# A change to a kernel

A Trainium2 kernel in Tile for eight cores. Each change is traced through the code before it is run; then its result is given, and at the end why.

## The inputs

From the reference program:

~~~python
D_MODEL = 2048
BATCH = 1
SEQ = 256
DEPTH = 1
GRID_W = 64
CTX_LEN = 256
N_HEADS_ATTN = 16
HEAD_DIM = 64
D_ATTN = N_HEADS_ATTN * HEAD_DIM
D_MIX = D_MODEL
D_CONV = D_MIX - D_ATTN
N_CONV_GROUPS = 16
CONV_WIDTH = 3
WIN_H = 8
WIN_W = 16
ROW_BLOCK = 2
D_FF = 5632
ROPE_BASE = 10000.0
EPS = 1e-6
N_MOD = 9
SPLITS = (D_ATTN, 2 * D_ATTN, 3 * D_ATTN, 3 * D_ATTN + D_CONV, 3 * D_ATTN + 2 * D_CONV)
D_IN = 3 * D_ATTN + 3 * D_CONV
kernel_name = "hybrid_na_shortconv_macaron_dit_layer"
_drawn_inputs = setup_float32
def setup_float32(seed: int = 0) -> dict:
    key = jax.random.key(0)
    ks = jax.random.split(key, 24)
    f32 = jnp.float32
    L, D = DEPTH, D_MODEL
    def nrm(k, shape, s):
        return jax.random.normal(k, shape, f32) * s
    def gain(k, shape):
        return 1.0 + 0.05 * jax.random.normal(k, shape, f32)
    return {
        "x": nrm(ks[0], (BATCH, SEQ, D), 1.0),
        "c": nrm(ks[1], (BATCH, D), 1.0),
        "ctx": nrm(ks[2], (BATCH, CTX_LEN, D), 1.0),
        "c_ctx": nrm(ks[3], (D,), 1.0),
        "w_ada": nrm(ks[4], (L, D, N_MOD * D), 0.5 * D ** -0.5),
        "b_ada": nrm(ks[5], (L, N_MOD * D), 0.02),
        "ff1_norm": gain(ks[6], (L, D)),
        "ff1_w_in": nrm(ks[7], (L, D, 2 * D_FF), D ** -0.5),
        "ff1_w_out": nrm(ks[8], (L, D_FF, D), D_FF ** -0.5),
        "mix_norm": gain(ks[9], (L, D)),
        "w_in": nrm(ks[10], (L, D, D_IN), D ** -0.5),
        "q_norm": gain(ks[11], (L, HEAD_DIM)),
        "k_norm": gain(ks[12], (L, HEAD_DIM)),
        "rpb": nrm(ks[13], (L, N_HEADS_ATTN, 2 * WIN_H - 1, 2 * WIN_W - 1), 0.1),
        "conv_w": nrm(ks[14], (L, CONV_WIDTH, D_CONV), CONV_WIDTH ** -0.5),
        "conv_b": nrm(ks[15], (L, D_CONV), 0.02),
        "out_norm_attn": gain(ks[16], (L, D_ATTN)),
        "out_norm_conv": gain(ks[17], (L, D_CONV)),
        "w_out": nrm(ks[18], (L, D_MIX, D), D_MIX ** -0.5),
        "ff2_norm": gain(ks[19], (L, D)),
        "ff2_w_in": nrm(ks[20], (L, D, 2 * D_FF), D ** -0.5),
        "ff2_w_out": nrm(ks[21], (L, D_FF, D), D_FF ** -0.5),
    }
def setup_float32(seed=0):
    import zlib
    import numpy as np
    out = dict(_drawn_inputs(seed))
    spreads = {}
    factors = {'ff1_norm': 7.116,
     'mix_norm': 2.911,
     'q_norm': 8.0,
     'k_norm': 8.0,
     'rpb': 40.716,
     'conv_b': 64.0,
     'out_norm_attn': 25.79,
     'out_norm_conv': 25.75,
     'ff2_norm': 8.0}
    for name, (base, spread) in spreads.items():
        noise = np.random.default_rng([zlib.crc32(name.encode()), seed]).standard_normal(out[name].shape)
        drawn = base * np.exp(spread * noise) if base else spread * noise
        out[name] = __import__('jax').numpy.asarray(drawn.astype(out[name].dtype))
    for name, factor in factors.items():
        out[name] = (out[name] * factor).astype(out[name].dtype)
    return out
def setup_inputs():
    return {k: jnp.asarray(v).astype(jnp.bfloat16) for k, v in setup_float32(0).items()}
~~~

## The kernel

This version passes the check below. Parts that the changes do not touch are left out, as marked.

~~~python
import numpy as np
import ml_dtypes
import concourse.bass as bass
import concourse.tile as tile
from concourse import mybir
BF = mybir.dt.bfloat16
F32 = mybir.dt.float32
F16 = mybir.dt.float16
HS = 2.0 ** -6
ALU = mybir.AluOpType
ACT = mybir.ActivationFunctionType
AX = mybir.AxisListType
# ... lines 13 to 49 left out
def kernel(tc, ins, outs):
# ... lines 51 to 57 left out
    with (
        tc.sbuf_pool(name="cst", bufs=1) as cp,
        tc.sbuf_pool(name="wts", bufs=1) as wp,
# ... lines 61 to 63 left out
    ):
# ... lines 65 to 68 left out
        def PS(shape, dt=F32, bank=None):
            b = rot[nbank[0] % len(rot)] if bank is None else bank
            nbank[0] += bank is None
            return pp.tile(shape, dt, name=f"bank{b}", tag=f"bank{b}")
        hist = []
        DEPTH = [4]
        def bulk(out, in_, depth=None, after=None):
            depth = depth or DEPTH[0]
            i = nc.sync.dma_start(out=out, in_=in_)
            if len(hist) >= depth:
                tc.add_manual_dep(i.ins, hist[-depth].ins.name, SYNC, reason="throttle")
            if after is not None:
                tc.add_manual_dep(i.ins, after.ins.name, SYNC, reason="throttle")
            hist.append(i)
            return i
# ... lines 84 to 86 left out
        pid = nc.sync.partition_id()
# ... lines 88 to 100 left out
        wada = ins["w_ada"][0].rearrange("(p k) c -> p k c", k=16)
        ada_sb = {}
        ADA_SLOT = {1: "wq0", 0: "wq1", 4: "wm0", 3: "wm1", 2: "wm2", 5: "ada", 7: ("ffin9", "ffin11", "ffin13", "ffin15"), 6: ("ffin8", "ffin10", "ffin12", "ffin14"), 8: "ada"}
        def load_ada(j, after=None):
            if isinstance(ADA_SLOT[j], tuple):
                ada_sb[j] = [wp.tile([128, 4, 256], BF, name=f"ada{j}_{q}", tag=t) for q, t in enumerate(ADA_SLOT[j])]
                for q, t in enumerate(ada_sb[j]):
                    bulk(t[:], wada[:, q * 4:(q + 1) * 4, bass.ds(pid * 256 + j * 2048, 256)])
                return
            t = wp.tile([128, 16, 256], BF, name=f"ada{j}", tag=ADA_SLOT[j])
            for hf in range(2):
                bulk(t[:, hf * 8:(hf + 1) * 8, :], wada[:, hf * 8:(hf + 1) * 8, bass.ds(pid * 256 + j * 2048, 256)], after=after)
                after = None
            ada_sb[j] = t
        load_ada(1)
        for cc in range(2):
            nc.sync.dma_start(out=par[12 + 9 * cc:21 + 9 * cc, :], in_=bav[:, bass.ds(pid * 2 + cc, 1), :].rearrange("j c q -> j (c q)"))
        load_ada(0)
        def load_brow(j, tag):
            brow[j] = T([1, 256], BF, f"brow{j}", tag=tag)
            return nc.sync.dma_start(out=brow[j][:], in_=ins["b_ada"][:, bass.ds(pid * 256 + j * 2048, 256)])
# ... lines 122 to 129 left out
        def load_ffin(v, nm, ks, ts, after=None):
            for k in ks:
                t = wp.tile([128, 2, 704], BF, name=f"{nm}{k}", tag=f"ffin{k}")
                bulk(t[:], v[:, k, :, bass.ds(pid * 704, 704)], after=after)
                after = None
# ... lines 135 to 137 left out
        w1o = [wp.tile([128, 2, 2048], BF, name=f"w1o{i}", tag=f"wq{i}") for i in (2,)]
# ... lines 139 to 146 left out
        for nm, v in (("d", HS * HS * EPS), ("h", 64 * EPS), ("o", EPS)):
# ... lines 148 to 181 left out
        def norm_b(xT, i, t):
            t16 = t[:].bitcast(F16)
            for g in range(2):
                ps = PS([128, 8, 128], F16)
# ... lines 186 to 188 left out
                (nc.vector.tensor_copy if g else nc.scalar.copy)((xT[g][:, :, i * 128:(i + 1) * 128] if isinstance(xT, list) else xT[:, g * 8:(g + 1) * 8, i * 128:(i + 1) * 128]), ps[:])
# ... lines 190 to 199 left out
        pps = PS([128, 32], BF)
        nc.tensor.transpose(pps[:, :30], par[:30, :], ident[:30, :30])
        pt = T([128, 32], F32, "pt", pool=cp)
        nc.vector.tensor_copy(pt[:, :30], pps[:, :30])
        pb1 = T([128, 18], F32, "pb1", pool=cp)
        nc.vector.tensor_scalar(pb1[:], pt[:, 12:30], 1.0, None, ALU.add)
        def ada_mm(j, bank=None, hs=(0, 1), ps=None):
            ps = PS([128, 2, 2], F32, bank) if ps is None else ps
            for h in hs:
                for k in range(16):
                    nc.tensor.matmul(ps[:, h, :], lhsT=ada_sb[j][:, k, h * 128:(h + 1) * 128], rhs=csv[:, k, :], start=(k == 0), stop=(k == 15))
            return ps
        class AdaVec:
            def __init__(self, j, tags, nv=1):
                self.j, self.k, self.n = j, 0, nv
                self.acc = [T([128, 256], F32, f"acc{a}{j}", tag=tags[a]) for a in range(2)]
                self.out = [T([128, 256], F16, f"accx{a}") for a in range(2)]
            def step(self, n):
                for i in range(self.k, self.k + n):
                    k, v, a = (i, 0, i % 2) if self.n == 1 else (i // 2, i % 2, i % 2)
                    w = ada_sb[self.j]
                    w = w[k // 4][:, k % 4, :] if isinstance(w, list) else w[:, k, :]
                    c = csf[:, k, v:v + 1]
                    dst = self.out[a] if i >= 16 * self.n - 2 else self.acc[a]
                    if i < 2:
                        nc.vector.tensor_scalar(dst[:], w, c, None, ALU.mult)
# ... lines 226 to 233 stand in the diff
                    for v, outs in enumerate(sets):
                        for a, o in enumerate(outs):
                            nc.tensor.matmul(ps[:, h, v:v + c], lhsT=o[:, h * 128:(h + 1) * 128], rhs=ones[:, 0:c], start=(a == 0), stop=(a == len(outs) - 1))
                return ps
            def row(self, *a, **kw):
                return sum_row(self.j, [o[:] for o in self.out], *a, **kw)
        def sum_row(j, outs, name, dt, mul, tag=None, bank=None):
            ps = PS([128, 256], F32, bank)
            for a, o in enumerate(outs):
                nc.tensor.matmul(ps[:], lhsT=ones[:], rhs=o, start=(a == 0), stop=False)
            nc.tensor.matmul(ps[:], lhsT=ones[0:1, :], rhs=brow[j][:], start=False, stop=True)
            o = T([128, 256], dt, name, tag=tag)
            nc.scalar.activation(o[:], ps[:], ACT.Copy, scale=mul)
            return o
        class AdaProd(AdaVec):
            def __init__(self, j, tags, nv=1, pool=ap, outs=("tb1", "rbc")):
                self.j, self.k, self.n, self.sums = j, 0, nv, []
                self.m = 32 // len(tags) // 2
                self.pr = [T([128, self.m, 256], F16, f"pr{j}{a}", tag=t, pool=pool) for a, t in enumerate(tags)]
                self.out = [T([128, 256], F16, f"accy{a}", tag=outs[a]) for a in range(nv)]
            def step(self, n):
                for i in range(self.k, self.k + n):
                    (v, k), m = divmod(i, 16), self.m
                    w = ada_sb[self.j]
                    w = w[k // 4][:, k % 4, :] if isinstance(w, list) else w[:, k, :]
                    nc.scalar.activation(self.pr[k // m][:, k % m, :], w, ACT.Copy, scale=csf[:, k, v:v + 1])
                    if k % m == m - 1:
                        self.sums += [(v, k // m, h) for h in (4, 2, 1) if 2 * h <= m] + ([(v, k // m, 0)] if k >= m else [])
                self.k += n
            def add(self, n=1):
                for _ in range(min(n, len(self.sums))):
                    v, q, h = self.sums.pop(0)
                    p, o = self.pr[q], self.out[v]
                    if h == 0:
                        nc.vector.tensor_tensor(o[:], o[:], p[:, 0, :], ALU.add)
                    elif h == 1:
                        nc.vector.tensor_tensor(p[:, 0, :] if q else o[:], p[:, 0, :], p[:, 1, :], ALU.add)
                    else:
                        nc.vector.tensor_tensor(p[:, 0:h, :], p[:, 0:h, :], p[:, h:2 * h, :], ALU.add)
        def bias2(j, b=None):
            src = (pt[:, 12:30] if b is None else b[:]).rearrange("p (c j) -> p j c", c=2)[:, j]
            return src.unsqueeze(2).to_broadcast([128, 2, 2])
# ... lines 276 to 282 stand in the diff
            else:
                nc.vector.tensor_tensor(dst, t[:], g, ALU.mult)
        def ada_shift(j, dst, bank=None):
            ps = ada_mm(j, bank)
            return nc.vector.tensor_tensor(dst, ps[:], bias2(j), ALU.add)
        def ada_gate(j, dst, mul):
            ps = ada_mm(j)
            nc.vector.tensor_tensor(dst, ps[:], bias2(j), ALU.add)
            if mul != 1.0:
                nc.vector.tensor_scalar(dst, dst, mul, None, ALU.mult)
        def ag(out, in_, pat, stream=None, extra=()):
            pairs = [(out, in_, pat)] + list(extra)
            with tc.collective(replica_groups=GROUPS, shared_outs=[o for o, _, _ in pairs], sems=1, stream=stream) as cc:
                (recv,) = cc.sems
                n = 0
                for o, i, p in pairs:
                    n += cc.remote_dma_broadcast_einops(o, i, remote_sem=recv, repeat=p, sizes={"a": 4, "p": 16} if "(a p)" in p else None)
                cc.wait_inc(recv, n, acquire=[o for o, _, _ in pairs])
        def ag2(out, in_, out2, in2, mid=None):
            with tc.collective(replica_groups=GROUPS, shared_outs=[out, out2], sems=2) as cc:
                r0, r1 = cc.sems
                n0 = cc.remote_dma_broadcast_einops(out, in_, remote_sem=r0, repeat="R p f -> S p R f")
                if mid:
# ... lines 306 to 314 left out
        def keep_warm(n):
            ps = PS([128, 512], F32)
# ... lines 317 to 322 left out
        ada_scale(1, 0, m1s[:, :, 0:2])
# ... lines 324 to 343 left out
        def swiglu(dst, s, lo, hi):
            nc.vector.scalar_tensor_tensor(dst[0:64], lo, HS, s[0:64], ALU.mult, ALU.mult)
            if hi is not None:
                nc.vector.scalar_tensor_tensor(dst[64:128], hi, HS, s[64:128], ALU.mult, ALU.mult)
        nbank[0] = 0
        banks = [PS([128, 512], F32) for _ in range(6)]
# ... lines 350 to 352 left out
        load_ffin(w1v, "w1_", range(3, 8), w1, after=m1_here)
        ct = [T([128, 2048], BF, f"ct{i}", tag=f"rcv{i}") for i in range(2)]
        bulk(ct[0][:], ins["ctx"][0, 0:128, :])
        load_ffin(w1v, "w1_", range(8, 9), w1)
        bulk(ct[1][:], ins["ctx"][0, 128:256, :])
# ... lines 358 to 369 left out
        for qt in range(2):
            for h in range(2):
                for a in range(2):
                    off = h * 465 + (7 - (2 * qt + 1 - a)) * 31 + 15 - 63
                    src = bass.AP(rp[:].tensor, off, [[1, 64], [31, 4], [1, 64]])
# ... lines 375 to 377 left out
        nc.sync.dma_start(out=xs[:], in_=ins["x"][0].rearrange("(t p) c -> p t c", p=128)[:, :, bass.ds(pid * 256, 256)])
        nc.sync.dma_start(out=csd[:], in_=ins["ctx"][0].rearrange("(t p) c -> p t c", p=128)[:, :, bass.ds(pid * 256, 256)])
        load_ada(2)
        load_ada(3)
        load_ada(4)
        w1o = [wp.tile([128, 2, 2048], BF, name=f"w1o{i}", tag=f"wq{i}") for i in range(2)] + w1o
        for k in range(6):
            n = 128 if k < 5 else 64
            bulk(w1o[k // 2][:n, k % 2, :], ins["ff1_w_out"][0, k * 128:k * 128 + n, :])
        wo = wp.tile([128, 16, 256], BF, name="wo", tag="wo")
        wov = ins["w_out"][0].rearrange("(k p) c -> p k c", p=128)
        wmix = [wp.tile([128, 16, 2, 128], BF, name=f"wmix{i}", tag=f"wm{i}") for i in range(3)]
        wmv = ins["w_in"][0].rearrange("(k p) (s c) -> p k s c", p=128, s=6)
        load_ada(5)
        for hf in range(2):
            bulk(wo[:, hf * 8:(hf + 1) * 8, :], wov[:, hf * 8:(hf + 1) * 8, bass.ds(pid * 256, 256)])
        def load_mix(i, pieces=range(8), after=None):
            for p in pieces:
                k, s = p % 4 * 4, p // 4
                bulk(wmix[i][:, k:k + 4, s, :], wmv[:, k:k + 4, 2 * i + s, bass.ds(pid * 128, 128)], after=after)
                after = None
        load_mix(0)
        for k in range(16):
            if k in (10, 13):
# ... lines 402 to 406 left out
                if i == 1:
# ... lines 408 to 410 left out
                    a2.step(5)
# ... lines 412 to 424 left out
        a3 = AdaProd(3, ("tok0", "tok1"), 2)
        a2.step(5)
        a3.step(6)
        class FFIn:
            def __init__(self, w, h, n, nm):
                self.w, self.h, self.n, self.nm = w, h, n, nm
                ps = PS([128, n], F32)
# ... lines 432 to 435 left out
            def pair(self, i, dst, dst5):
                n = self.n
                ps = PS([128, 2, n], F32)
# ... lines 439 to 450 left out
        for i in range(5):
            ffc.pair(i, hidc[:, i, :], hidc[:, 5, :])
            if i == 1:
                ada_scale(4, 2, g2[:], HS)
            a3.step((10, 9, 7, 0, 0)[i])
            for _ in range((8, 8, 6, 0, 0)[i]):
                a2.step(1)
# ... lines 458 to 461 left out
        def mods_done():
            nc.vector.tensor_scalar(gate1[:], a2.cols()[:], 0.5 / HS, None, ALU.mult)
            nc.vector.scalar_tensor_tensor(gate1[:], bias2(2), 0.5 / HS, gate1[:], ALU.mult, ALU.add)
            nc.vector.tensor_tensor(s2[:], a3.cols()[:], bias2(3), ALU.add)
            shx.shift(s2[:, :, 0])
            shc.shift(s2[:, :, 1])
        t5, p5 = ada_sb[5], ada_sb[5][:].bitcast(F16)
# ... lines 469 to 473 left out
        load_ada(7)
        load_ada(6)
# ... lines 476 to 479 left out
        class FF2In:
            def __init__(self, w, h, n, nm):
                self.w, self.h, self.n, self.nm = w, h, n, nm
                self.ps0 = PS([128, n + 1], F32)
# ... lines 484 to 495 left out
            def pair(self, i, ks, ps=None):
                n = self.n
                ps = PS([128, 2, n + 1], F32) if ps is None else ps
# ... lines 499 to 515 left out
        def shard_T(src, nm):
            o = T([128, 2, 256], F32, nm)
            ps = PS([128, 2, 256], BF)
# ... lines 519 to 531 left out
        nc.vector.tensor_scalar(cgb[:, 0:1], pt[:, 7:8], 1.0 / HS, None, ALU.mult)
# ... lines 533 to 540 left out
        def ff1_out_part(hid, half, snd, Ss):
            for S in Ss:
                d = S * 2 + half
                ps = PS([128, 256], F32)
# ... lines 545 to 556 left out
        def stats_col(dst, srcs, n, bank=None, copy=None):
            m = n // 128
            ps = PS([128, m], F32, bank)
# ... lines 560 to 563 left out
        def rstd_cols(r8, m, nm):
            r = T([128, m], F32, f"rc{nm}")
            nc.vector.tensor_reduce(r[:], r8.rearrange("p r m -> p m r"), AX.X, ALU.add)
            rsqrt(r[:], r[:], HS * HS / D, HS * HS * EPS, [128, m], f"c{nm}")
# ... lines 568 to 573 left out
        def bcast_diags(dst, dg, bank=None):
            ps = PS([128, len(dg), 128], F32, bank)
# ... lines 576 to 581 left out
        class Share:
            def __init__(self, n, nm):
# ... lines 584 to 586 left out
                if nm == "c":
                    self.hf = [T([128, 8, n + 2], F16, f"full{nm}{h}", tag=("cnTa", "cnTb")[h]) for h in range(2)]
                    self.h = lambda k: self.hf[k % 2][:, k // 2, :]
# ... lines 590 to 602 left out
            def stats(self, copy=None, bank=None):
                return stats_col(self.col[:], [self.sq[:, 0, :], self.sq[:, 1, :]], self.n, bank, copy=copy)
            def ap(self, h=None):
                if h is None:
                    return self.full[:].rearrange("p r h f -> p r (h f)"), self.xb[:].rearrange("p h f -> p (h f)")
                return self.hf[h][:], self.xb[:, h, :]
# ... lines 609 to 611 left out
            nc.vector.tensor_tensor(bias[:, qt], bias[:, qt], mask.unsqueeze(1).to_broadcast([128, 2, 256]), ALU.add)
        GA = "R p f -> S p R f"
        A2 = "R p S f -> S p R f"
        x1 = xTs
        x1c = cTs
        shx = Share(256, "x")
        shc = Share(256, "c")
        rx = [T([128, 8, 256], F16, f"rcvx{h}", tag=f"rcv{h}") for h in range(2)]
        rc = [T([128, 8, 256], F16, f"rcvc{h}", tag=f"tok{h}") for h in range(2)]
        cx = tc.collective(replica_groups=GROUPS, sems=9,
                           shared_outs=[t[:] for t in rx + rc] + [shx.full[:], shx.r8[:], shc.hf[0][:], shc.hf[1][:], shc.r8[:]])
        cc = cx.__enter__()
        sm = cc.sems
        LO, HI = range(4), range(4, 8)
        last = [None]
        def send(hid, half, rcv, sem, mid={}):
            snd = T([128, 8, 256], F16, f"snd{half}")
            for S in range(8):
                last[0] = ff1_out_part(hid, half, snd, range(S, S + 1))
                if S in mid:
                    mid[S]()
            return cc.remote_dma_broadcast_einops(rcv[half][:], snd[:], remote_sem=sem, rearrange=A2)
        grow = []
        def row5():
            return sum_row(5, [p5[:, a, :] for a in range(2)], "grow", F16, 1.0)
        a7 = AdaVec(7, ("ta0", "tb0"))
        a6 = AdaProd(6, ("ffin1", "ffin3", "ffin5", "ffin7"), pool=wp)
        def a67(n7, n6, d=0):
            a7.step(n7)
            a6.step(n6)
            a6.add(d)
        n = send(hidx, 0, rx, sm[0], {0: mods_done, 3: lambda: a67(1, 0), 4: lambda: a67(1, 0), 5: lambda: a67(1, 1), 6: lambda: a67(1, 1), 7: lambda: a67(1, 1)})
        cc.wait_inc(sm[0], n, acquire=[rx[0][:]])
        n = send(hidx, 1, rx, sm[1], {S: lambda: a67(1, 1) for S in range(8)})
        resid(x1[:, 0, :], rx[0], xTs[:, 0, :], gate1[:, 0, 0:1])
        shx.half(0, x1[:, 0, :], g2[:, 0, 0:1])
        cc.wait_inc(sm[1], n, acquire=[rx[1][:]])
        def x_res():
            resid(x1[:, 1, :], rx[1], xTs[:, 1, :], gate1[:, 1, 0:1])
            shx.half(1, x1[:, 1, :], g2[:, 1, 0:1])
            o, i = shx.ap()
            return cc.remote_dma_broadcast_einops(o, i, remote_sem=sm[2], repeat=GA)
        nx = []
        g3 = T([128, 2, 2], F32, "g3")
        s3 = T([128, 2, 2], F32, "s3")
        nc0 = send(hidc, 0, rc, sm[4], {0: lambda: a67(1, 1), 1: lambda: a67(1, 1), 2: lambda: (a67(1, 1), grow.append(row5())),
                                        3: lambda: nx.append(x_res()), 4: lambda: a67(0, 1), 5: lambda: a67(0, 1), 6: lambda: a67(0, 0, 3), 7: lambda: a67(0, 0, 3)})
        load_mix(1, range(3, 6), after=last[0])
        hmx = shx.h
        snd = T([128, 8, 256], F16, "snd1")
        ff1_out_part(hidc, 1, snd, range(1))
        shx.stats()
        nx.append(cc.remote_dma_broadcast_einops(shx.r8[:], shx.col[:], remote_sem=sm[3], repeat=GA))
        cc.wait_inc(sm[2], nx[0], acquire=[shx.full[:]])
        cc.wait_inc(sm[3], nx[1], acquire=[shx.r8[:]])
        for S in range(1, 8):
            snd_last = ff1_out_part(hidc, 1, snd, range(S, S + 1))
            if S < 4:
                a6.add(2)
        nc1 = cc.remote_dma_broadcast_einops(rc[1][:], snd[:], remote_sem=sm[5], rearrange=A2)
        cc.wait_inc(sm[4], nc0, acquire=[rc[0][:]])
        def core_sum(r8, m, nm):
            r = T([128, m], F32, f"cs{nm}")
            last[0] = nc.vector.tensor_reduce(r[:], r8.rearrange("p r m -> p m r"), AX.X, ALU.add)
            return r
        rcx = core_sum(shx.r8[:], 2, "x")
        load_mix(1, range(6, 8), after=last[0])
        ars(rcx[:], rcx[:], HS * HS / D, "d")
# ... lines 680 to 683 left out
        def proj(s, h, ks=range(16), ps=None, bank=None):
            ks, ks0 = list(ks), 0
            ps = PS([128, 257], F32, bank) if ps is None else ps
# ... lines 687 to 689 left out
        def scaled(ps, rb, nm, tag):
            b = T([128, 1], F32, f"b{nm}")
            if nm == "c1":
                nc.vector.tensor_scalar(b[:], ps[:, 256:257], HS, None, ALU.mult)
# ... lines 694 to 705 left out
        def head_ss(sq, bank):
            ps = PS([128, 256], F32, bank)
# ... lines 708 to 713 left out
        def head_rot_mm(g, bank):
            ps = PS([128, 256], F32, bank)
# ... lines 716 to 725 left out
        def v_T(ps, rb, nm, tag, t0):
# ... lines 727 to 732 left out
            def fin(bank):
                pv = PS([128, 2, 128], BF, bank)
                for tt in range(2):
                    nc.tensor.transpose(pv[:, tt, :], vb[:, tt * 128:(tt + 1) * 128], ident)
                return lambda: nc.scalar.copy(vv[:, t0:t0 + 2, :], pv[:])
            return fin
        BB = [rot[(nbank[0] + i) % 8] for i in range(8)]
        conv1 = proj(4, hmx, bank=BB[0])
        dgx = [T([128, 128], F32, f"dg{j}") for j in range(2)]
        def dgj(j):
            return lambda: nc.vector.tensor_scalar(dgx[j][:], eyf[:], rcx[:, j:j + 1], None, ALU.mult)
        resid(x1c[:, 0, :], rc[0], cTs[:, 0, :], gate1[:, 0, 1:2], [dgj(0), dgj(1)])
        i = shc.half(0, x1c[:, 0, :], g2[:, 0, 1:2])
        load_ffin(w2v, "w2_", (0,), w2, after=i)
        o, i = shc.ap(0)
        nh0 = cc.remote_dma_broadcast_einops(o, i, remote_sem=sm[6], repeat=GA)
        cc.wait_inc(sm[5], nc1, acquire=[rc[1][:]])
        conv2 = proj(5, hmx, range(8), bank=BB[1])
        bcast_diags(rbx[:].rearrange("p (a b) -> p a b", a=2), dgx, BB[2])
        proj(5, hmx, range(8, 16), conv2)
        resid(x1c[:, 1, :], rc[1], cTs[:, 1, :], gate1[:, 1, 1:2])
        i = shc.half(1, x1c[:, 1, :], g2[:, 1, 1:2])
        load_ffin(w2v, "w2_", range(2, 16, 2), w2, after=i)
# ... lines 756 to 763 stand in the diff
        cc.wait_inc(sm[6], nh0, acquire=[shc.hf[0][:]])
        cc.wait_inc(sm[7], nh1, acquire=[shc.hf[1][:]])
        cc.wait_inc(sm[8], n2, acquire=[shc.r8[:]])
# ... lines 767 to 772 stand in the diff
        cvf = [T([128, 8, 128], BF, f"cvf{t}", tag=("snd0", "cTs")[t]) for t in range(2)]
        cvs = [T([128, 128], BF, f"cvs{t}") for t in range(2)]
        c8 = T([128, 8, 2], F32, "c8")
        ccol = T([128, 2], F32, "ccol")
        csq = T([128, 256], BF, "csq")
        af = [T([128, 8, 128], BF, f"af{qt}", tag=f"rcv{qt}") for qt in range(2)]
        a8 = [T([128, 8, 1], F32, f"a8{qt}") for qt in range(2)]
        acol = [T([128, 1], F32, f"acol{qt}") for qt in range(2)]
        ff0 = [T([128, 8, 130], F16, f"fullf0{h}", tag=("tok0", "snd1")[h]) for h in range(2)]
        xb0 = [T([128, 130], F16, f"xbf0{h}") for h in range(2)]
        ff1 = T([128, 8, 2, 130], F16, "fullf1", tag="tok1")
        xb1 = T([128, 2, 130], F16, "xbf1")
        f8 = [T([128, 16, 1], F32, "r8f0"), T([128, 8, 1], F32, "r8f1")]
        fcol = [T([128, 2], F32, "colf0"), T([128, 1], F32, "colf1")]
        cx = tc.collective(replica_groups=GROUPS, sems=9, shared_outs=[c8[:], ff1[:]] + [t[:] for t in cvf + af + a8 + ff0 + f8])
        cc = cx.__enter__()
        sm = cc.sems
        def gather(pairs, sem):
            return sum(cc.remote_dma_broadcast_einops(o, i, remote_sem=sem, repeat=GA) for o, i in pairs)
        def gate_wo(q):
            nc.gpsimd.tensor_tensor(wo[:, q * 4:q * 4 + 4, :], wo[:, q * 4:q * 4 + 4, :], grow[0][:].unsqueeze(1).to_broadcast([128, 4, 256]), ALU.mult)
        for q in range(4):
            gate_wo(q)
        c1t, c1b = scaled(conv1, rbx[:], "c1", "sil1")
        c2t, c2b = scaled(conv2, rbx[:], "c2", "tc0")
        nc.scalar.activation(c1t[:], c1t[:], ACT.Identity, bias=c1b[:], scale=HS)
        gq, sqq = head_a(qp, rbx[:], 0, "q", "ta0", F16)
        kp = proj(1, hmx, range(8), bank=BB[4])
        prq = head_rot_mm(gq, BB[5])
        ssq = head_ss(sqq, BB[6])
# ... lines 803 to 808 left out
        ars(rcc[:], rcc[:], HS * HS / D, "d")
# ... lines 810 to 813 left out
        kcp = proj(1, hmc, range(0, 16, 2), bank=BB[7])
        x1t = [[T([128, 128], F32, "x1t0", tag="csd"), T([128, 128], F32, "x1t1", tag="xbc")], [T([128, 256], F32, "x1t2", tag="xbx")]]
        pxt = PS([128, 2, 256], F32, BB[5])
# ... lines 817 to 819 left out
        prk = head_rot_mm(gk, BB[0])
        ssk = head_ss(sqk, BB[1])
# ... lines 822 to 825 left out
        rbc = T([128, 256], F32, "rbc")
        bcast_diags(rbc[:].rearrange("p (a b) -> p a b", a=2), dgc, BB[2])
        proj(1, hmc, range(1, 16, 2), kcp)
        rk = head_sqrt(ssk, "k", "tc1")
        t1k = rot_a(gk, "tb1")
        t2k = rot_b(prk, "s51")
        nc.vector.tensor_tensor(t1k[:], t1k[:], t2k[:], ALU.add)
        nc.vector.tensor_tensor(kT[:, 0:256], t1k[:], rk[:], ALU.mult)
        gc, sqc_ = head_a(kcp, rbc[:], 1, "kc", "sil0", F32)
        UNITS = [(qt, h) for qt in range(2) for h in range(2)]
        SB = [BB[5], BB[6], BB[0], BB[3]]
        scb = {u: PS([128, 512], F32, SB[i]) for i, u in enumerate(UNITS)}
        def qk(u, lo):
            qt, h = u
            hp = slice(h * 64, (h + 1) * 64)
            ks = slice(lo * 256, (lo + 1) * 256)
            nc.tensor.matmul(scb[u][:, ks], lhsT=qT[hp, qt * 128:(qt + 1) * 128], rhs=kT[hp, ks], start=False, stop=True, skip_group_check=True)
        mx = T([128, 2, 4], F32, "mx")
        nm = T([128, 4], F32, "nm")
        def lmax(i):
            nc.vector.tensor_reduce(mx[:, 0, i:i + 1], scb[UNITS[i]][:, 0:256], AX.X, ALU.max, negate=True)
        for i, u in enumerate(UNITS):
            nc.tensor.matmul(scb[u][:, 0:256], lhsT=anti, rhs=bias[:, u[0], u[1], :], start=True, stop=False, skip_group_check=True)
# ... lines 849 to 854 stand in the diff
        nc.scalar.activation(warm[:], rkc[:, 0:1], ACT.Exp, scale=0.0)
        for i in range(3):
            lmax(i)
        nc.vector.tensor_tensor(kT[:, 256:512], gc[:], rkc[:], ALU.mult)
        lmax(3)
        for u in UNITS:
            qk(u, 1)
        proj(2, hmx, range(10, 16), vp)
        ypc = PS([128, 256], F32, BB[2])
        for i in range(3):
            nc.tensor.matmul(ypc[:], lhsT=tap[i], rhs=zp[:, i:i + 256], start=(i == 0), stop=(i == 2))
        vcp = proj(2, hmc, bank=BB[4])
        yc = T([128, 256], F32, "yc")
        ycg = T([128, 256], F32, "ycg", tag="tb0")
        prt = [T([128, 2, 512], F16, f"pr{qt}", tag=("hidx", "hidc")[qt]) for qt in range(2)]
        sums = T([128, 4], F32, "sums")
        dgs = {}
        def soft_a(u):
            qt, h = u
            i = qt * 2 + h
            nc.vector.tensor_reduce(mx[:, 1, i:i + 1], scb[u][:, 256:512], AX.X, ALU.max, negate=True)
            nc.vector.tensor_tensor(nm[:, i:i + 1], mx[:, 0, i:i + 1], mx[:, 1, i:i + 1], ALU.min)
            nc.scalar.activation(prt[qt][:, h, :], scb[u][:], ACT.Exp, bias=nm[:, i:i + 1], accum_out=sums[:, i:i + 1])
# ... lines 878 to 883 left out
        def soft_c(u):
            qt, h = u
            ps = PS([128, 4, 128], F32, SB[qt * 2 + h])
            for kt in range(4):
                nc.tensor.matmul(ps[:, kt, :], lhsT=prt[qt][:, h, kt * 128:(kt + 1) * 128], rhs=dgs[u][:], start=True, stop=True)
            pT = T([128, 4, 128], F16, f"pT{qt}{h}", tag={(0, 0): "tb1", (1, 0): "rbc"}.get(u))
            return pT, ps
        def soft_d(u, pT):
            (nc.vector.tensor_copy if u[1] else nc.scalar.copy)(pT[0][:], pT[1][:])
            return pT[0]
        def pv(qt, pts):
            po = PS([128, 128], F32, SB[qt * 2])
            for kt in range(4):
                for h in range(2):
                    hp = slice(h * 64, (h + 1) * 64)
                    nc.tensor.matmul(po[hp], lhsT=vv[:, kt, hp], rhs=pts[h][:, kt, :], start=(kt == 0), stop=(kt == 3), skip_group_check=True)
            asn = T([128, 128], BF, f"asn{qt}")
            asq = T([128, 128], BF, f"asq{qt}")
            nc.vector.tensor_scalar(asn[:], po[:], pt[:, 6:7], None, ALU.mult)
            nc.scalar.activation(asq[:], po[:], ACT.Square)
            return asn, asq
        for u in UNITS:
            soft_a(u)
        vx_fin = v_T(vp, rbx[:], "vx", "ta1", 0)
# ... lines 908 to 913 stand in the diff
        vc_out = vc_fin(BB[4])
        conv0 = proj(3, hmx, range(4), bank=BB[7])
        p00 = soft_d((0, 0), p00)
        vx_out()
        p01 = soft_d((0, 1), p01)
        p10 = soft_d((1, 0), p10)
        vc_out()
        p11 = soft_d((1, 1), p11)
        pvs, na = [], []
        for qt, pts in enumerate(((p00, p01), (p10, p11))):
            asn, asq = pv(qt, pts)
            pvs.append((asn, asq))
            if qt == 0:
                nc.vector.tensor_scalar(yc[:], ypc[:], 1.0 / HS, pt[:, 11:12], ALU.mult, ALU.add)
            na.append(gather([(af[qt][:], asn[:])], sm[qt]))
            proj(3, hmx, (range(4, 6), range(6, 13))[qt], conv0)
        for t, (asn, asq) in enumerate(pvs):
            stats_col(acol[t][:], [asq[:]], 128, (BB[4], BB[1])[t])
            na.append(gather([(a8[t][:], acol[t][:])], sm[8]))
        proj(3, hmx, range(13, 16), conv0)
        nc.scalar.activation(ycg[:], ypc[:], ACT.Identity, bias=cgb[:, 1:2], scale=cgb[:, 0:1])
        nc.scalar.activation(warm[:], sums[:, 0:1], ACT.Abs_reciprocal_sqrt, bias=eps["o"][:], scale=1.0)
        c0b = T([128, 1], F32, "bc0")
# ... lines 937 to 942 left out
        nc.vector.scalar_tensor_tensor(yc[:], c0t[:], c0b[:], yc[:], ALU.add, ALU.mult)
        nc.scalar.activation(csq[:], yc[:], ACT.Square)
        ncv = [gather([(cvf[t][:], cvs[t][:])], sm[2 + t]) for t in range(2)]
        for h in range(2):
            nc.vector.tensor_copy(xb0[h][:, 128:130], s3[:, h, 0:1].to_broadcast([128, 2]))
        nc.vector.tensor_copy(xb1[:, :, 128:130], s3[:, :, 0].unsqueeze(2).to_broadcast([128, 2, 2]))
        for t in range(2):
            cc.wait_inc(sm[t], na[t], acquire=[af[t][:]])
        cc.wait_inc(sm[8], na[2] + na[3], acquire=[a8[t][:] for t in range(2)])
        def w_out_mm(s, src, ps, cols=slice(0, 256)):
            for r in range(8):
                nc.tensor.matmul(ps[:], lhsT=src[:, r, :], rhs=wo[:, s * 8 + r, cols], start=(r == 0), stop=(r == 7))
            return ps
        def rcol(r8, m, nm):
            r = core_sum(r8[:], m, nm)
            ars(r[:], r[:], 1.0 / 1024, "o")
            return r
        x2t = x1t
        ras = [rcol(a8[t], 1, f"a{t}") for t in range(2)]
        pas = [w_out_mm(0, af[0], PS([128, 256], F32, SB[0]))]
        stats_col(ccol[:], [csq[:]], 256, BB[7])
        nc8 = gather([(c8[:], ccol[:])], sm[4])
        for h in range(2):
            nc.vector.scalar_tensor_tensor(x2t[0][h][:], pas[0][:, H[h]], ras[0][:, 0:1], x1t[0][h][:], ALU.mult, ALU.add)
        cc.wait_inc(sm[2], ncv[0], acquire=[cvf[0][:]])
# ... lines 968 to 973 stand in the diff
        junk = [T([128, 256], BF, f"jf{t}", tag="csq") for t in range(1)]
        for h in range(2):
            nc.vector.scalar_tensor_tensor(x2t[0][h][:], pcs[h][:], rcs[:, 0:1], x2t[0][h][:], ALU.mult, ALU.add)
        for h in range(2):
            px = PS([128, 128], F32, (BB[4], SB[0])[h])
            nc.tensor.transpose(px[:], x2t[0][h][:], eyf[:])
            nc.vector.tensor_scalar(xb0[h][:, 0:128], px[:], g3[:, h, 0:1], None, ALU.mult)
            nf.append(gather([(ff0[h][:], xb0[h][:])], sm[5 + h]))
        pc1 = w_out_mm(1, cvf[1], PS([128, 256], F32, BB[7]))
        for h in range(2):
            nc.scalar.activation(junk[0][:, 0:128], x2t[0][h][:], ACT.Square, accum_out=fcol[0][:, h:h + 1])
        nf[1] += gather([(f8[0][:].rearrange("p (r h) o -> p r (h o)", h=2), fcol[0][:])], sm[6])
        nc.vector.scalar_tensor_tensor(x2t[1][0][:], pas[1][:], ras[1][:, 0:1], x1t[1][0][:], ALU.mult, ALU.add)
        nc.vector.scalar_tensor_tensor(x2t[1][0][:], pc1[:], rcs[:, 1:2], x2t[1][0][:], ALU.mult, ALU.add)
        px = PS([128, 2, 128], F32, SB[1])
        for h in range(2):
            nc.tensor.transpose(px[:, h, :], x2t[1][0][:, H[h]], eyf[:])
        for h in range(2):
            xb_done = nc.vector.tensor_scalar(xb1[:, h, 0:128], px[:, h, :], g3[:, h, 0:1], None, ALU.mult)
        nf.append(gather([(ff1[:].rearrange("p r h f -> p r (h f)"), xb1[:].rearrange("p h f -> p (h f)"))], sm[7]))
        nc.scalar.activation(junk[0][:], x2t[1][0][:], ACT.Square, accum_out=fcol[1][:])
        nf[2] += gather([(f8[1][:], fcol[1][:])], sm[7])
        rot[:] = [BB[i] for i in (1, 2, 3, 7, 4, 0, 5, 6)]
        nbank[0] = 0
        cc.wait_inc(sm[5], nf[0], acquire=[ff0[0][:]])
        cc.wait_inc(sm[6], nf[1], acquire=[ff0[1][:], f8[0][:]])
        cc.wait_inc(sm[7], nf[2], acquire=[ff1[:], f8[1][:]])
# ... lines 1001 to 1011 stand in the diff
        hid2, lo2 = [], []
        rb2 = [T([128, 128], F32, f"rb2{t}") for t in range(2)]
        for t in range(2):
            hs = T([128, 5, 128], BF, f"hs{t}", tag=("hidx", "hidc")[t])
            ls = T([64, 128], BF, f"ls{t}")
            hfa = [T([128, 8, 2, 128], BF, f"hfa{t}", tag=("xnT", "cnTa")[t]), T([128, 8, 1, 128], BF, f"hfc{t}", tag=("xTs", "cnTb")[t])]
            hf_ = [hfa, T([128, 8, 2, 128], BF, f"hfb{t}", tag=f"snd{t}")]
            lf = T([128, 4, 128], BF, f"lf{t}", tag=("sq", "tc1")[t])
            ff2 = FF2In(w2, (lambda k: ff0[k % 2][:, k // 2, :]) if t == 0 else (lambda k: ff1[:, k // 2, k % 2, :]), 128, f"f{t}")
            if t == 0:
                ff2.first(EV)
                part = [ff2.pair(i, EV) for i in range(5)]
# ... lines 1024 to 1029 stand in the diff
                for tt in range(2):
                    bcast_diags(rb2[tt][:].unsqueeze(1), dgf[tt])
                ff2.first(OD[1])
            else:
                ff2.first(range(16))
            for i in range(5):
                ps = ff2.pair(i, OD[1], part[i]) if t == 0 else ff2.pair(i, range(16))
# ... lines 1037 to 1043 stand in the diff
                    ag(hfa[0][:].rearrange("p r a f -> p r (a f)"), hs[:, 0:2, :].rearrange("p a f -> p (a f)"), "R p f -> S p R f",
                       extra=[(hfa[1][:].rearrange("p r a f -> p r (a f)"), hs[:, 2:3, :].rearrange("p a f -> p (a f)"), "R p f -> S p R f")])
            ag(hf_[1][:].rearrange("p r a f -> p r (a f)"), hs[:, 3:5, :].rearrange("p a f -> p (a f)"), "R p f -> S p R f",
               extra=[(lf[:], ls[:], "R (a p) f -> S (R p) a f")])
            hid2.append(hf_)
            lo2.append(lf)
        for t in range(2):
            ps = PS([128, 256], F32)
            seq = [(hid2[t][0][a // 2][:, r, a % 2, :], w2o[a // 2][:, a % 2, r, :]) for a in range(3) for r in range(8)]
            seq += [(hid2[t][1][:, r, a, :], w2o[(3 + a) // 2][:, (3 + a) % 2, r, :]) for a in range(2) for r in range(8)]
            seq += [(lo2[t][:, a, :], w2l[:, a, :]) for a in range(4)]
            for i, (l, r) in enumerate(seq):
                nc.tensor.matmul(ps[:], lhsT=l, rhs=r, start=(i == 0), stop=(i == len(seq) - 1))
            if t == 0:
                gtok = a8v.row("gtok", F32, 0.5, "yc")
            ot = T([128, 256], F32, f"ot{t}", tag=("ta0", "tb0")[t])
            nc.vector.tensor_tensor(ot[:], ps[:], gtok[:], ALU.mult)
            ob = T([128, 256], BF, f"ob{t}")
            if t == 0:
                for h in range(2):
                    nc.vector.tensor_tensor(ob[:, H[h]], ot[:, H[h]], x2t[0][h][:], ALU.add)
            else:
                nc.vector.tensor_tensor(ob[:], ot[:], x2t[1][0][:], ALU.add)
            of = T([128, 8, 256], BF, f"of{t}", tag=f"rcv{t}")
            ag(of[:], ob[:], "R p f -> S p R f")
            nc.sync.dma_start(out=outs[0][0, t * 128:(t + 1) * 128, :], in_=of[:].rearrange("p r f -> p (r f)"))
~~~

## The check

Each version is built for the chip and then run in the instruction-level simulator with its race detector on. The run must end, and the outputs must be finite and agree with the reference within bounds. A version can fail by a data race, a semaphore race, a deadlock, NaN or inf, wrong values, a read of memory that it has not written, or a refusal by the build. The simulator fills memory that was never written with NaN and refuses most reads of bytes that still belong to an earlier tile. Tile gives a tile its slot at its first write; tiles of one tag take their slots in the order in which the code first writes them, while other ready work may be reordered; a deadlock over slots is found when the kernel is built. The race detector takes semaphore waits and drains, with what follows from them, as order. Queue order serves between TensorE's matmuls and transposes, except in the row-tile case below; on another engine it does not order a compute instruction's write after an earlier compute instruction's read, whatever the distance. It also counts as data races, when nothing orders them, two engines on one PSUM bank and 32-partition quadrant, reads included; two matmuls from different row tiles of one tiling mode into one bank and quadrant; and two Pool instructions in which different Q7 cores both read or both write the same 16 partitions, the cores being counted from each operand's start partition. A wait on an engine's compute instruction covers its earlier compute instructions. Most reads of SBUF or PSUM bytes last written under another tensor's name are refused, padding included.

## Change 1, to the kernel above

~~~diff
--- before.py
+++ after.py
@@ -226,8 +226,8 @@
                     else:
                         nc.vector.scalar_tensor_tensor(dst[:], w, c, self.acc[a][:], ALU.mult, ALU.add)
                 self.k += n
-            def cols(self, bank=None):
-                ps = PS([128, 2, 2], F32, bank)
+            def cols(self, bank=None, ps=None):
+                ps = PS([128, 2, 2], F32, bank) if ps is None else ps
                 sets = [self.out] if self.n == 1 else [[o] for o in self.out]
                 c = 3 - len(sets)
                 for h in range(2):
@@ -276,7 +276,7 @@
         def ada_scale(j, grow, dst, mul=1.0, bank=None, ps=None):
             ps = ada_mm(j, bank) if ps is None else ps
             t = T([128, 2, 2], F32, f"adat{j}")
-            nc.vector.tensor_tensor(t[:], ps[:], bias2(j, pb1), ALU.add)
+            nc.vector.tensor_tensor(t[:], ps if isinstance(ps, bass.AP) else ps[:], bias2(j, pb1), ALU.add)
             g = pt[:, grow:grow + 2].unsqueeze(2).to_broadcast([128, 2, 2])
             if mul != 1.0:
                 nc.vector.scalar_tensor_tensor(dst, t[:], float(mul), g, ALU.mult, ALU.mult)
@@ -756,8 +756,6 @@
         o, i = shc.ap(1)
         nh1 = cc.remote_dma_broadcast_einops(o, i, remote_sem=sm[7], repeat=GA)
         qp = proj(0, hmx, range(12), bank=BB[3])
-        ada_scale(7, 4, g3[:], HS, None, a7.cols(BB[4]))
-        nc.vector.tensor_tensor(s3[:], a6.cols(BB[4])[:], bias2(6), ALU.add)
         here = shc.stats(nc.scalar.copy, BB[2])
         proj(0, hmx, range(12, 16), qp)
         n2 = cc.remote_dma_broadcast_einops(shc.r8[:], shc.col[:], remote_sem=sm[8], repeat=GA)
@@ -767,6 +765,10 @@
         cx.__exit__(None, None, None)
         load_ffin(w2v, "w2_", range(1, 13, 2), w2)
         DEPTH[0] = 2
+        ada8 = ada_sb[8] = wp.tile([128, 16, 256], BF, name="ada8", tag=ADA_SLOT[8])
+        def load_ada8(hf, after=None):
+            bulk(ada8[:, hf * 8:(hf + 1) * 8, :], wada[:, hf * 8:(hf + 1) * 8, bass.ds(pid * 256 + 8 * 2048, 256)], after=after)
+        load_ada8(0)
         w2l = wp.tile([128, 4, 256], BF, name="w2l", tag="w2l")
         w2ov = ins["ff2_w_out"][0].rearrange("(r f) c -> f r c", r=8)
         hmc = shc.h
@@ -849,6 +851,9 @@
         for i, u in enumerate(UNITS):
             qk(u, 0)
         vp = proj(2, hmx, range(4), bank=BB[1])
+        ps76 = PS([128, 2, 2, 2], F32, BB[7])
+        a7.cols(ps=ps76[:, 0])
+        a6.cols(ps=ps76[:, 1])
         sskc = head_ss(sqc_, BB[4])
         proj(2, hmx, range(4, 10), vp)
         rkc = head_sqrt(sskc, "kc", "ta0")
@@ -908,6 +913,8 @@
         for u in UNITS:
             soft_b(u)
         vc_fin = v_T(vcp, rbc[:], "vc", "tc0", 2)
+        ada_scale(7, 4, g3[:], HS, None, ps76[:, 0])
+        nc.vector.tensor_tensor(s3[:], ps76[:, 1], bias2(6), ALU.add)
         p00, p01 = soft_c((0, 0)), soft_c((0, 1))
         vx_out = vx_fin(BB[1])
         p10, p11 = soft_c((1, 0)), soft_c((1, 1))
@@ -968,6 +975,7 @@
         cc.wait_inc(sm[4], nc8, acquire=[c8[:]])
         cc.wait_inc(sm[3], ncv[1], acquire=[cvf[1][:]])
         rcs = rcol(c8, 2, "cv")
+        load_ada8(1, last[0])
         pcs = [w_out_mm(1, cvf[0], PS([128, 128], F32, (SB[2], SB[3])[h]), H[h]) for h in range(2)]
         pas.append(w_out_mm(0, af[1], PS([128, 256], F32, SB[1])))
         nf = []
@@ -1001,11 +1009,11 @@
         cx.__exit__(None, None, None)
         nc.scalar.activation(warm[:], g3[:, 0, 0:1], ACT.Silu)
         load_ffin(w2v, "w2_", (13, 15), w2, after=xb_done)
-        load_ada(8)
         for r in range(8):
             nc.sync.dma_start(out=w2l[r * 16:(r + 1) * 16], in_=ins["ff2_w_out"][0, r * 704 + 640:(r + 1) * 704, :].rearrange("(a p) c -> p a c", p=16)[:, :, bass.ds(pid * 256, 256)])
         a8v = AdaProd(8, ("rcv0", "rcv1"))
         load_brow(8, "rbx")
+        a8v.step(12)
         w2o = [wp.tile([128, 2, 8, 256], BF, name=f"w2o{i}", tag=f"wq{i}") for i in range(3)]
         for k in range(5):
             bulk(w2o[k // 2][:, k % 2], w2ov[k * 128:(k + 1) * 128, :, bass.ds(pid * 256, 256)])
@@ -1024,6 +1032,7 @@
                 dgf = []
                 for tt in range(2):
                     dgf.append(diags(rstd_cols(f8[tt][:], 1, f"f{tt}"), 1, tt))
+                a8v.add(3)
                 ff2.first(OD[0])
                 for i in range(5):
                     ff2.pair(i, OD[0], part[i])
@@ -1037,7 +1046,7 @@
                 if i == 0:
                     ff2.begin(rb2[t][:])
                 ff2.finish(i, ps, hs[:, i, :], ls)
-                a8v.step(((0, 2, 2, 2, 2), (3, 3, 2, 0, 0))[t][i])
+                a8v.step(((0, 2, 0, 2, 0), (0, 0, 0, 0, 0))[t][i])
                 if t == 1:
                     a8v.add(2)
                 if i == 2:
~~~

### Trace

1. Diff, in order.
- `cols` gains `ps=None`; `ada_scale` accepts an access pattern as `ps`.
- `ada_scale(7, ...)` and the `s3` add leave the place before `shc.stats`; both used BB[4].
- `ada8` [128,16,256] BF, tag "ada", is created after the collective exit; half 0 loads there.
- `ps76` [128,2,2,2] F32 in BB[7]; `a7.cols` and `a6.cols` fill it after `vp`.
- `g3` and `s3` are computed from `ps76` after `vc_fin`.
- `load_ada8(1, last[0])` follows `rcs`; `load_ada(8)` goes.
- `a8v.step(12)` follows `load_brow(8)`; `a8v.add(3)` follows `dgf`; the later step tuples shrink.

2. Shapes. `ps76[:, 0]` is [128,2,2]. In `cols`, `ps[:, h, v:v + c]` gives [128,c]. `a7` has n=1, so `sets=[self.out]`, c=2, and each h gets two matmuls, start on a=0 and stop on a=1. `a6` is built with the default nv=1, so it has one output and c=2, with one matmul per h, start and stop together. The `isinstance` test returns the slice unchanged; a plain tile still gets `[:]`. The shapes agree with `bias2`, [128,2,2].

3. Do starts in one shared bank destroy earlier sums? By the Trainium skill's PSUM page, a first matmul clears written bits over the bank, not data. For `a7`, h=0 gets both matmuls before h=1 starts, so no group is open when a clear comes. `a6` never adds. The eight values per partition stay intact if the group order is kept, and same-tile TensorE accesses keep queue order.

4. Bank BB[7]. Order of tiles: `kcp = proj(1, hmc, ..., bank=BB[7])`, finished by `proj(1, hmc, range(1, 16, 2), kcp)` and read by `head_a(kcp, ...)`; then `ps76`; then `conv0 = proj(3, hmx, range(4), bank=BB[7])`. The readers of `ps76`, `ada_scale(7...)` and the `s3` add, stand before `conv0` in the code. Thus each tile is dead in code order before the next is written, and the slot release gives the cross-engine wait. BB[4] merely loses two short tiles: `kp` still takes it later.

5. What do the sums read when they move? `a7.out` has tags accx0/accx1; the only printed later creators of those names are none (`a8v` is an AdaProd). `a6.out` is "accy0" with tag "tb1". Between the old and new places stands `t1k = rot_a(gk, "tb1")`. So a later tile of the slot is written, in code order, before `a6.cols` reads the earlier one. Question: overwritten data, or a slot deadlock?

6. Overwriting is excluded: `t1k` gets its slot at first write, which waits for the release of accy0, and that release depends on the `a6.cols` matmuls. A deadlock needs those matmuls to depend on `t1k`. Their needs:
- accy0 itself, finished by the `a6.add` calls.
- the BB[7] slot, hence `kcp` read by `head_a(kcp, rbc[:], 1, "kc", "sil0", F32)`.
- for that, `rbc` from `bcast_diags(..., dgc, BB[2])`, from `rcc`, not from `t1k`.
- `a7.cols`, needing accx and the same BB[7] slot.

The `qk(u, 0)` matmuls, which need `kT` and so `t1k`, come before `a6.cols` in code, but write the `scb` tiles in BB[5], BB[6], BB[0] and BB[3]. `vp` is in BB[1]. Neither feeds `ps76`. Ready work may be reordered, so the sums can be scheduled ahead of `qk` and `t1k`.

7. Could the cycle close through `head_a`'s slots? It would if `gk`, read by `rot_a`, sat in "sil0": then `gc` waits for `gk`, `gk` for `t1k`, `t1k` for accy0, accy0 for `ps76`, `ps76` for `kcp`, and `kcp` for `gc`. The line that gives `gk` its tag is left out, as is the body of `head_a`. The printed tags are t1k "tb1", t2k "s51", rk "tc1"; nothing printed puts `gk` in "sil0". The printed graph is acyclic; this stays the main risk.

8. Other "tb1" tiles: `pT00` takes the tag after `t1k`, in `soft_c((0, 0))`, now after both `cols` calls; then the `a8v` output. "rbc" is not held by `a6`, since nv=1. These follow in code order.

9. `g3` and `s3`: printed readers are the `xb0`/`xb1` fills with `s3`, `xb0` and `xb1` scaling with `g3`, and the warm Silu. All stand after `vc_fin`. The `s3` add has one PSUM input, legal for VectorE. No printed reader is left in front.

10. `ada8`. Its slot "ada" last held `ada5`, read as `p5` by `row5()` in the `send(hidc, 0, ...)` callbacks, well earlier; the release covers it. `ada_sb[8]` is set to the same tile, so `step` reads `w[:, k, :]` under that name. Half 0 covers k 0..7, half 1 k 8..15: 16 written. `load_ada8(1, last[0])`: `core_sum` for "cv" has just set `last[0]` to its reduce. That reduce needs the `c8` gather, sent earlier, and no later DMA. With DEPTH 2 the throttle only points backwards; `w2_13` waits on older entries and `xb_done`. No loop arises.

11. Counts for `a8v`. m = 32//2//2 = 8. `step(12)` does k=0..11; k=7 queues (4,2,1), three sums, as 7 < 8 gives no fourth. `add(3)` pops exactly these; the third writes the output from p[:,0]+p[:,1]. Then t=0 steps 0,2,0,2,0: k=12,13 at i=1, k=14,15 at i=3. That makes 16, and k=15 queues (4,2,1,0). At t=1 `add(2)` runs on i=0 and i=1, popping four; the last adds p[:,0] to the output. Later calls find an empty list. `a8v.row` comes after all seven.

12. Slots for `a8v.pr`: "rcv0"/"rcv1" held `af`, read by `pas[0]` and `pas[1]`, both before the step. `of{t}` takes them after all sums. `a8v.add(3)` reads what ScalarE wrote into pr[0]; Tile supplies that wait. The "tb1" output waits for `pT00`, read by `pv(0, ...)`, which is long past.

13. Weighing. No certain fault is found on the printed lines. The riskiest new access is `a6.cols(ps=ps76[:, 1])` reading accy0 behind `t1k` on the same tag; what closes it is that `ps76` hangs on `head_a(kcp, ...)`, not on `kT`, so the scheduler can bring the sums forward. If a hidden tag closes the loop, the failure would be a slot deadlock at build. The forecast is a pass, with D as the alternative.

Verdict before the run: it passes the check (chance of passing: 64 in 100).

### Result

The version deadlocked.

~~~text
concourse.bass_interp.DeadlockException: Deadlock detected!
Tile rot1_1744 (needed by I-1745, InstTensorTensor from kernel.py::720) is waiting for a slot of tag 'tb1' of pool 'act' (bufs=1); all of that tag's slots are held by accy0_1131.
Tile bank2_1760 (needed by I-1766, InstMatmult from kernel.py::850) is waiting for a slot of tag 'bank2' (without tag= or offset=, a tile's tag is its name) of pool 'ps' (bufs=1); all of that tag's slots are held by bank2_1722.
If the tiles on a line above must be live at the same time, raise bufs= for their tag or give some of them another tag.
Core 0, ins I-1747, InstTensorTensor from kernel.py::724 deadlocked waiting for instruction I-1745, InstTensorTensor from kernel.py::720 to start in instruction I-1747
Core 0, ins I-1748, InstTensorTensor from kernel.py::834 deadlocked waiting for instruction I-1745, InstTensorTensor from kernel.py::720 to complete in instruction I-1748
Core 0, ins I-1748, InstTensorTensor from kernel.py::834 deadlocked waiting for instruction I-1747, InstTensorTensor from kernel.py::724 to complete in instruction I-1748
Core 0, ins I-1749, InstTensorTensor from kernel.py::835 deadlocked waiting for instruction I-1748, InstTensorTensor from kernel.py::834 to complete in instruction I-1749
Core 0, ins I-1751, InstTensorCopy from kernel.py::695 deadlocked waiting for instruction I-1749, InstTensorTensor from kernel.py::835 to start in instruction I-1751
Core 0, ins I-1753, InstTensorTensor from kernel.py::697 deadlocked waiting for instruction I-1751, InstTensorCopy from kernel.py::695 to start in instruction I-1753
Core 0, ins I-1755, InstActivation from kernel.py::702 deadlocked waiting for instruction I-1751, InstTensorCopy from kernel.py::695 to complete in instruction I-1755
Core 0, ins I-1755, InstActivation from kernel.py::702 deadlocked waiting for instruction I-1753, InstTensorTensor from kernel.py::697 to complete in instruction I-1755
[cut]
~~~

## Trying a fix

rot1_1744 is t1k = rot_a(gk, "tb1"); its slot is held by accy0_1131, a6.out. The change moved accy0's last reader, a6.cols, behind t1k. That sum writes ps76 in BB[7], free only once head_a has read kcp. The message queues I-1751 (line 695), likely in head_a(kcp), behind I-1749 (line 835, kT), which needs I-1748 (834), which needs I-1745 (720). So t1k waits for a6.cols and a6.cols for t1k. bank2_1722 is likely prk, read by I-1747 (724); the bias matmul at 850 waits behind it. While both share the one slot of "tb1", accy0 must be read before t1k. Just before kcp, BB[7] can carry a6's sum and the s3 add, still past shc.stats. accx0/accx1 have no later tenant, so a7.cols stays in its new place and g3 late.

~~~diff
--- before.py
+++ after.py
@@ -814,4 +814,5 @@
         gk, sqk = head_a(kp, rbx[:], 1, "k", "ta1", F16)
         dgc = diags(rcc, 2)
+        nc.vector.tensor_tensor(s3[:], a6.cols(BB[7])[:], bias2(6), ALU.add)
         kcp = proj(1, hmc, range(0, 16, 2), bank=BB[7])
         x1t = [[T([128, 128], F32, "x1t0", tag="csd"), T([128, 128], F32, "x1t1", tag="xbc")], [T([128, 256], F32, "x1t2", tag="xbx")]]
@@ -852,7 +853,5 @@
             qk(u, 0)
         vp = proj(2, hmx, range(4), bank=BB[1])
-        ps76 = PS([128, 2, 2, 2], F32, BB[7])
-        a7.cols(ps=ps76[:, 0])
-        a6.cols(ps=ps76[:, 1])
+        ps7 = a7.cols(BB[7])
         sskc = head_ss(sqc_, BB[4])
         proj(2, hmx, range(4, 10), vp)
@@ -914,6 +913,5 @@
             soft_b(u)
         vc_fin = v_T(vcp, rbc[:], "vc", "tc0", 2)
-        ada_scale(7, 4, g3[:], HS, None, ps76[:, 0])
-        nc.vector.tensor_tensor(s3[:], ps76[:, 1], bias2(6), ALU.add)
+        ada_scale(7, 4, g3[:], HS, None, ps7)
         p00, p01 = soft_c((0, 0)), soft_c((0, 1))
         vx_out = vx_fin(BB[1])
~~~

The a6 matmuls and the s3 add now precede kcp and t1k in code, and neither needs them, so accy0 frees "tb1". BB[7] then serves a6's sum, kcp, ps7 and conv0 in turn, each read before the next is written. No tile is added to SBUF. The left-out lines before kcp and the new ada8 loads could hide a second fault; a pass is likelier. Chance of passing: 82 in 100.

The patched version passed the check.

The run confirms that reading `accy0` before `kcp` and `t1k` removes the deadlock, and it shows no second fault; the patched version was not run on a chip. The patch cures the fault. It gives up the joint `ps76` tile and the late `s3`; `g3` stays late. `kcp` now also waits for the `s3` add. By the printed code, the old place before `shc.stats` should do as well; that was not run with `a7.cols` late. The absence of later accx tenants holds on printed lines only.

## Why change 1 failed

The rule that decides the case comes from the code and the message: with one slot per tag, the old tile's last reader must not depend on the new tile's writer, engine order included. The default `outs=("tb1", "rbc")` of `AdaProd` gave `accy0` that shared tag. Before the change, `a6.cols(BB[4])` stood before `rot_a` and needed neither `t1k` nor anything queued behind it, so the slot could always be released.

On a chip. The build stops while the instructions are being ordered, so no program exists and nothing reaches a chip.

The trace in hindsight. Step 5 found the exact pair and asked about a slot deadlock; step 6 closed it wrongly: "Ready work may be reordered, so the sums can be scheduled ahead of `qk` and `t1k`." It followed data operands and the BB[7] slot, but not engine order. It assumed that the sums, and the `head_a(kcp, ...)` they need, were ready to move.

The printed code showed the order of the calls, though not the left-out bodies. On TensorE it also showed a further thing to check: the `qk(u, 0)` matmuls, which need `kT`, stand before `a6.cols`. So "Neither feeds `ps76`" was true of data but left the order of the queues open. The order that the message reports includes that of I-1745, I-1747, I-1748, I-1749 and I-1751, each of the last four waiting for an earlier one to start or complete. That I-1751 belongs to `head_a(kcp, ...)` is inferred from its place behind the `kT` product: that body is left out, and the message is cut before it reaches `ps76`.

Step 7 looked for the loop in a tag of `gk`; no such tag was needed. Its "The printed graph is acyclic" was false once the engine-order edges are counted. Step 13 repeated step 6's claim as the closing line. Its alternative, D, was right. The count of seven sums in step 11 holds.

To carry over. When a change moves a tile's last read behind the first write of the next tile of the same one-slot tag, trace what that read waits for, through PSUM slots and through the earlier instructions on its engines, back to the new writer. Permission to reorder ready work does not break the ring unless the read is ready without that writer.
